# A change to a kernel

A Trainium2 kernel in raw Bass. Each change is traced through the code before it is run; then its result is given, and at the end why.

## The inputs

From the reference program:

~~~python
D_MODEL = 1024
BATCH = 1
SEQ = 1024
DEPTH = 1
CHUNK = 64
GDN_DK = 128
GDN_DV = 128
GDN_HEADS = D_MODEL // GDN_DV
GDN_QK_W = GDN_HEADS * GDN_DK
GDN_V_W = GDN_HEADS * GDN_DV
GDN_CONV = 4
GDN_CONV_W = 2 * GDN_QK_W + GDN_V_W
L2_EPS = 1e-6
RMS_EPS = 1e-6
SWA_HEAD_DIM = 64
SWA_Q_HEADS = D_MODEL // SWA_HEAD_DIM
SWA_KV_HEADS = 2
SWA_GROUP = SWA_Q_HEADS // SWA_KV_HEADS
SWA_Q_W = SWA_Q_HEADS * SWA_HEAD_DIM
SWA_KV_W = SWA_KV_HEADS * SWA_HEAD_DIM
WINDOW = 128
WIN_CHUNKS = WINDOW // CHUNK
N_BUCKETS = 32
MAX_DISTANCE = 128
PROJ_SIZES = (GDN_CONV_W, GDN_V_W, GDN_HEADS, GDN_HEADS, SWA_Q_W, SWA_KV_W, SWA_KV_W, D_MODEL, D_MODEL)
PROJ_WIDTH = sum(PROJ_SIZES)
N_GROUPS = 4
EXPERTS_PER_GROUP = 8
N_EXPERTS = N_GROUPS * EXPERTS_PER_GROUP
TOP_K = 2
EXPERT_FF = D_MODEL // 2
EXPERT_BLOCK = 256
LN_EPS = 1e-5
DEEPNORM_ALPHA = (2 * DEPTH) ** 0.25
DEEPNORM_BETA = (8 * DEPTH) ** -0.25
kernel_name = 'hybrid_gdn_swa_sink_hmoe_deepnorm_block'
~~~

The reference program's inputs, by name, type and shape:

~~~text
x: float32 [1, 1024, 1024]
c: float32 [1, 1024]
ln_in_g: float32 [1024]
ln_in_b: float32 [1024]
rel_bias: float32 [32, 16]
w_ada: float32 [1, 1024, 6144]
b_ada: float32 [1, 6144]
w_in: float32 [1, 1024, 7440]
conv_w: float32 [1, 4, 3072]
a_log: float32 [1, 8]
dt_bias: float32 [1, 8]
gdn_norm_w: float32 [1, 128]
sinks: float32 [1, 16]
w_out: float32 [1, 1024, 1024]
ln1_g: float32 [1, 1024]
ln1_b: float32 [1, 1024]
w_group: float32 [1, 1024, 4]
b_group: float32 [1, 4]
w_router: float32 [1, 1024, 32]
b_router: float32 [1, 32]
w_gate: float32 [1, 32, 1024, 512]
w_up: float32 [1, 32, 1024, 512]
w_down: float32 [1, 32, 512, 1024]
ln2_g: float32 [1, 1024]
ln2_b: float32 [1, 1024]
~~~

## The kernel

This version passes the check below. Parts that the changes do not touch are left out, as marked.

~~~python
from contextlib import ExitStack
import numpy as np
import concourse.bass as bass
from concourse import mybir
F32 = mybir.dt.float32
F16 = mybir.dt.float16
U32 = mybir.dt.uint32
I32 = mybir.dt.int32
ALU = mybir.AluOpType
ACT = mybir.ActivationFunctionType
X = mybir.AxisListType.X
P = 128
D = 1024
T = 1024
KC = D // P
TC = T // P
CHUNK = 64
H = 8
QH = 16
DH = 64
KEYS = 3 * CHUNK
# ... lines 22 to 27 left out
NB = 2 * T // P + E
# ... lines 29 to 38 left out
for _name, _w in (("ident", P), ("ones", P), ("cum", P), ("chunk_ones", P), ("half", 2 * P), ("ident_chunk", CHUNK), ("mask_t", CHUNK),
# ... lines 40 to 57 left out
def constants():
# ... lines 59 to 65 left out
    put("ones", np.ones((P, P)))
    put("cum", (same & (i <= j)) * 1.0)
    put("chunk_ones", same * 1.0)
    put("half", np.concatenate([(i < CHUNK) * np.ones((1, P)), (i >= CHUNK) * np.ones((1, P))], 1))
# ... lines 70 to 76 left out
    put("iota", j * np.ones((P, 1)))
    n = np.arange(2 * TC)[None, :]
    put("token", n // 2 * P + n % 2 * T + i + 1.0)
    put("fill", np.arange(8)[None, :] * 128.0 * np.ones((P, 1)))
# ... lines 81 to 101 left out
class Memory:
    def __init__(self, nc, ctx):
        self.nc, self.ctx, self.sems = nc, ctx, []
# ... lines 105 to 111 left out
    def sb(self, name, shape, dt=F32, ctx=None):
        return (ctx or self.ctx).enter_context(self.nc.sbuf_tensor(name, shape, dt))
    def const(self, name, rows=P):
        a, w = CONST[name]
        return self.table[0:rows, a:a + w]
# ... lines 117 to 120 left out
def prepare(nc, m, a):
    with ExitStack() as ctx:
# ... lines 123 to 127 left out
        ada_row = m.sb("ada_early_row", [1, 2 * D], ctx=ctx)
        part = m.sb("ada_early_partial", [P, 512], ctx=ctx)
# ... lines 130 to 139 left out
        vecs_t, vecs_ok, sig_ok, silu_ok, ada_mm, part_ok, row_ok, cols_mm = (m.sem(n) for n in (
            "vecs_transposed", "vecs_ready", "sig_c_ready", "silu_c_ready", "ada_summed", "ada_partial_ready", "ada_row_ready", "ada_columns"))
        var_ok, std_ok, z_ok, ada_ok, zt = m.sem("var_ready"), m.sem("std_ready"), m.sem("z_ready"), m.sem("ada_ready"), m.sem("z_transposed")
        u32_even, u32_odd, hi_ok, ut_ok = m.sem("u_float32_even"), m.sem("u_float32_odd"), m.sem("u_high_ready"), m.sem("ut_ready")
        dve_p = m.sem("dve_steps_prepare")
        ps = m.ps
# ... lines 146 to 151 left out
        def _(sp):
            sp.dma_start(m.table[:], a["table"]).then_inc(table_in, 16)
            sp.dma_start(vec_rows[:], a["vectors"]).then_inc(vecs_in, 16)
# ... lines 155 to 168 left out
        def _(pe):
            pe.wait_ge(table_in, 16)
            pe.wait_ge(vecs_in, 32)
            pe.transpose(ps[:, 0, 0:VEC_N], vec_rows[:], m.const("ident")[0:VEC_N, 0:VEC_N])
            pe.transpose(ps[:, 0, VEC_N:VEC_N + 96], conv_rows[:], m.const("ident")[0:96, 0:96]).then_inc(vecs_t, 1)
            pe.wait_ge(vecs_ok, 1)
            def ada(n):
# ... lines 176 to 179 left out
                else:
                    pe.wait_ge(part_ok, 1)
                    last = pe.matmul(ps[0:1, ROW[n], :], m.const("ones")[:, 0:1], part[:], start=True, stop=True)
                last.then_inc(ada_mm, 1)
            def columns(n):
                pe.wait_ge(row_ok, n + 1)
                for j in range(4 * n, 4 * n + 4):
                    last = pe.transpose(ps[:, 6, j:j + 1], ada_row[0:1, j * P:(j + 1) * P], m.const("ident")[0:1, 0:1])
                last.then_inc(cols_mm, 1)
            def turn(n):
# ... lines 190 to 192 left out
                for c in range(4):
                    last = pe.transpose(ps[:, 2 + n % 4, c * P:(c + 1) * P], x[:, 4 * half + c, k * P:(k + 1) * P], m.const("ident"))
# ... lines 195 to 210 left out
        def _(act):
# ... lines 212 to 215 left out
            for n in range(EARLY):
                act.wait_ge(ada_mm, n + 1)
                nc.scalar.copy(ada_row[:, n * 512:(n + 1) * 512], ps[0:1, ROW[n], :]).then_inc(row_ok, 1)
            act.wait_ge(ada_ok, 1)
# ... lines 220 to 233 left out
        def _(dve):
# ... lines 235 to 255 left out
            step(nc.vector.tensor_scalar(part[:], wada[:, EARLY - 1, 0, :], m.silu_c[:, 0:1], None, ALU.mult))
            for k in range(1, KC):
                step.settle()
                last = nc.vector.scalar_tensor_tensor(part[:], wada[:, EARLY - 1, k, :], m.silu_c[:, k:k + 1], part[:], ALU.mult, ALU.add)
# ... lines 260 to 270 left out
            nc.vector.tensor_tensor(m.mod[:, 1, :], m.mod[:, 1, :], ada[:, 0:KC], ALU.add).then_inc(ada_ok, 1)
            dve.wait_ge(ada_ok, 1)
# ... lines 273 to 284 left out
def attention(nc, m, a):
# ... lines 286 to 289 left out
    with ExitStack() as ctx:
# ... lines 291 to 311 left out
        ps, sinks = m.ps, m.small[:, 16:32]
# ... lines 313 to 318 left out
        def _(sp):
            sp.dma_start(rel[:], a["rel_bias"]).then_inc(rel_in, 16)
            for i in range(5):
# ... lines 322 to 326 left out
                else:
                    at = QB0 + (i - 1) * 2 * P
                    sp.dma_start(w_ring[:, i % 2, :, 0:2 * P], w[:, :, at:at + 2 * P]).then_inc(w_in[i % 2], 16)
# ... lines 330 to 336 left out
        def _(pe):
            def q_unit(n, first, end):
# ... lines 339 to 341 left out
                if first == 0:
# ... lines 343 to 345 left out
                    elif n in (4, 5):
                        pe.wait_ge(v_used, TC)
                    elif n >= 6:
# ... lines 349 to 355 left out
            def scores(t):
# ... lines 357 to 364 left out
                for pair in range(2):
                    j = 2 * qd + pair
                    for side, r in enumerate(side_rows):
# ... lines 368 to 370 left out
            def turn(t):
# ... lines 372 to 374 left out
                for h in range(4):
                    for s in range(2):
                        at = (h % 2) * 2 * P + s * P
                        last = pe.transpose(ps[:, 4 + h // 2, at:at + P], pr[:, t % 2, h, s * P:(s + 1) * P], m.const("ident"))
                last.then_inc(p_t, 1)
            def values(t):
# ... lines 381 to 384 left out
                for pair in range(2):
                    g = (2 * qd + pair) // 4
                    for s in range(2):
                        for side, r in enumerate(side_rows):
# ... lines 389 to 392 left out
            pe.matmul(ps[0:QH, 7, 0:320], rel[:], m.const("one_hot", BUCKETS), start=True, stop=True).then_inc(bias_mm, 1)
# ... lines 394 to 430 left out
        def _(act):
            def split_high(i):
# ... lines 433 to 435 left out
                elif i >= 3:
# ... lines 437 to 484 left out
        def _(dve):
            step = Steps(dve, dve_p)
            def split_low(i):
                dve.wait_ge(hi_ok, i + 1)
                n = WIDE if i == 0 else 2 * P
                nc.vector.scalar_tensor_tensor(w16[:, i % 2, 1, :, 0:n], w_ring[:, i % 2, :, 0:n], W_SCALE, w16[:, i % 2, 0, :, 0:n],
                                               ALU.mult, ALU.subtract).then_inc(lo_ok, 1)
            def mask(t):
                qd, c = place(t)
                dve.wait_ge(scores_mm, t + 1)
                if t >= 2:
                    dve.wait_ge(p_ok, t - 1)
                first = CHUNK if c == 0 else 0
                if c == 0:
                    step(nc.vector.memset(sp_[:, t % 2, :, 0:CHUNK], -BIG))
                for h in range(4):
                    at = (h // 2) * KEYS
                    last = nc.vector.tensor_tensor_reduce(out=sp_[:, t % 2, h, first:], in0=ps[:, h % 2, at + first:at + KEYS],
                                                          in1=bias[:, 4 * qd + h, first:], scale=1.0, scalar=-BIG, op0=ALU.add, op1=ALU.max,
                                                          accum_out=mx[:, t % 2, h:h + 1])
                last.then_inc(masked, 1)
                dve.wait_ge(masked, t + 1)
                step(nc.vector.scalar_tensor_tensor(neg_max[:, t % 2, :], mx[:, t % 2, :], -1.0, neg_sinks[:, 4 * qd:4 * qd + 4], ALU.mult, ALU.min))
                step.settle()
                nc.vector.tensor_tensor(sink_arg[:, t % 2, :], sinks[:, 4 * qd:4 * qd + 4], neg_max[:, t % 2, :], ALU.add).then_inc(max_ok, 1)
            def normalise(t):
                dve.wait_ge(exps, t + 1)
                r = rinv[:, t % 2, :]
                step(nc.vector.tensor_tensor(r, sums[:, t % 2, :], sink_exp[:, t % 2, :], ALU.add))
                step.settle()
                step(nc.vector.reciprocal(r, r))
                step.settle()
                if t >= 2:
                    dve.wait_ge(p_t, t - 1)
                nc.vector.tensor_tensor(pr[:, t % 2, :, CHUNK:CHUNK + KEYS], sp_[:, t % 2],
                                        r.rearrange("p (h o) -> p h o", o=1).to_broadcast([P, 4, KEYS]), ALU.mult).then_inc(p_ok, 1)
            def output(t):
                qd, c = place(t)
                dve.wait_ge(y_mm, t + 1)
                nc.vector.tensor_copy(m.yb[:, 2 * qd:2 * qd + 2, c * P:(c + 1) * P], ps[:, 6 + t % 2, 0:2 * P].rearrange("p (n q) -> p n q", n=2)
                                      ).then_inc(y_ok, 1)
            step(nc.vector.memset(kt[:, :, 0:CHUNK], 0.0))
            step(nc.vector.memset(vtok[:, 0, :], 0.0))
            step(nc.vector.memset(pr[:, :, :, 0:CHUNK], 0.0))
            step(nc.vector.tensor_scalar(neg_sinks[:], sinks, -1.0, None, ALU.mult))
            dve.wait_ge(bias_mm, 1)
            nc.vector.tensor_copy(rel_rows[:], ps[0:QH, 7, 0:320]).then_inc(bias_rows, 1)
            step.settle()
            dve.sem_inc(zeroed, 1)
            split_low(0)
            split_low(1)
            for c in range(TC):
                dve.wait_ge(v_mm, c + 1)
                nc.vector.tensor_scalar(vtok[:, c + 1, :], ps[:, 2 + c % 2, 0:P], 1.0 / W_SCALE, None, ALU.mult)
                nc.vector.tensor_scalar(m.ba[:, c, :], ps[:, 2 + c % 2, P:P + 16], 1.0 / W_SCALE, None, ALU.mult).then_inc(v_used, 1)
            split_low(2)
            split_low(3)
            dve.wait_ge(bias_in, 16)
            step(nc.vector.tensor_tensor(bias[:], bias[:], m.const("window").rearrange("p (o j) -> p o j", o=1).to_broadcast([P, QH, KEYS]), ALU.add))
            step.settle()
            for t in range(STEPS + 2):
                if t < STEPS:
                    mask(t)
                if 1 <= t <= STEPS:
                    normalise(t - 1)
                if t >= 2:
                    output(t - 2)
                if t == TC:
                    split_low(4)
def project(nc, m, a):
# ... lines 555 to 561 stand in the diff
        hi_ok, lo_ok = m.sem("w_qkv_high_ready"), m.sem("w_qkv_low_ready")
        raw = m.sb("conv_in", [P, 2, 4 + T], ctx=ctx)
        acc = m.sb("conv_out", [P, 2, T], ctx=ctx)
        silu = m.sb("qkv_silu", [P, 2, 2, T], ctx=ctx)
        sq = m.yb[:, 0:2, :]
# ... lines 567 to 573 stand in the diff
        ea = m.sb("exp_a_log", [P, H], ctx=ctx)
        ssq_rows = m.sb("k_square_sums_rows", [TC * H, P], ctx=ctx)
        gc_rows = m.sb("gc_rows", [TC * H, 2, P], ctx=ctx)
        inv = m.sb("k_inverse_norms", [P, 2, TC, H], ctx=ctx)
        eps = m.sb("norm_eps", [P, 1], ctx=ctx)
        tab, egl = m.tab, m.egl
        G, GC, NBETA, EKD, BG, BETA = range(6)
        ssq_in, ssq_t, root_ok, xa, beta_ok, ea_ok, y_ok, g_ok, sums_mm, exp_ok, tab_ok, gc_t, gc_row_ok, gc_out, eps_ok = (m.sem("scalars_" + n) for n in (
            "square_sums_in", "square_sums_turned", "roots", "softplus_arguments", "beta", "exp_a", "softplus_exps", "decays", "decay_sums", "exps",
            "decays_summed", "decays_turned", "decay_rows", "decay_rows_stored", "eps"))
        rows_in, z_in, z_ok, z_out = m.sem("ln_in_rows_in"), [m.sem("z_in0"), m.sem("z_in1")], m.sem("residual_ready"), [m.sem("residual_stored0"), m.sem("residual_stored1")]
        z_view = m.z_dram.rearrange("(c p) d -> p c d", p=P)
        res_view = m.res_dram.rearrange("(c p) d -> p c d", p=P)
        w_in = [m.sem("w_qkv_in0"), m.sem("w_qkv_in1")]
        mm, copied, tap_ok, conv_ok, silu_ok, sq_ok, ssq_mm, ssq_ok, zeroed, dve_p = (m.sem(n) for n in (
            "qkv_summed", "qkv_copied", "first_tap_ready", "conv_ready", "qkv_silu_ready", "squares_ready", "square_sums", "square_sums_ready",
            "project_zeroed", "dve_steps_project"))
        ada_in, part_ok, ada_mm, ada_ok = [m.sem("ada_late_in0"), m.sem("ada_late_in1")], m.sem("ada_late_partial"), m.sem("ada_late_summed"), m.sem("ada_late_row")
# ... lines 592 to 597 stand in the diff
        ada_flat = m.ada_dram.rearrange("(o r) d -> o (r d)", o=1)
        block = ctx.enter_context(nc.Block())
        @block.sync
        def _(sp):
            def load(p):
                if p >= 2:
                    sp.wait_ge(lo_ok, p - 1)
                sp.dma_start(w_ring[:, p % 2], w[:, :, p * 2 * P:(p + 1) * 2 * P]).then_inc(w_in[p % 2], 16)
# ... lines 606 to 615 stand in the diff
                        sp.wait_ge(z_out[h], 16 * c)
                    sp.dma_start(z[:, h, :], z_view[:, c, h * 512:h * 512 + 512]).then_inc(z_in[h], 16)
            load(0)
            load(1)
            load_ada(0)
            sp.dma_start(rows[:, 0, :], a["ln_in_g"].rearrange("(o d) -> o d", o=1).to_broadcast([P, D])).then_inc(rows_in, 16)
            sp.dma_start(rows[:, 1, :], a["ln_in_b"].rearrange("(o d) -> o d", o=1).to_broadcast([P, D])).then_inc(rows_in, 16)
            load_z(0)
            sp.dma_start(m.yb_dram.rearrange("n p t -> p n t"), m.yb[:]).then_inc(yb_out, 16)
# ... lines 625 to 631 stand in the diff
                    load_z(p - 3)
            load_ada(7)
            sp.wait_ge(yb_out, 16)
        @block.tensor
        def _(pe):
            def products(p):
                pe.wait_ge(lo_ok, p + 1)
                for b in range(2):
                    if p >= 1:
                        pe.wait_ge(copied, p * 2 + b - 1)
                    for half in range(2):
                        for n in range(3 * KC):
                            k, (i, j) = n // 3, PASSES[n % 3]
                            last = pe.matmul(ps[:, 2 * b + half, :], w16[:, p % 2, i, k, b * P:(b + 1) * P],
                                             m.u[:, j, k, half * 512:half * 512 + 512], start=(n == 0), stop=(n == 3 * KC - 1))
                    last.then_inc(mm, 1)
            def extras(p):
                if p in KEYED:
                    n = p - KEYED[0]
                    pe.wait_ge(sq_ok, n + 1)
                    pe.wait_ge(ssq_ok, 2 * n) if n >= 1 else pe.wait_ge(ada_ok, 4)
                    for b in range(2):
                        for half in range(2):
# ... lines 655 to 668 stand in the diff
                        last = pe.matmul(ps[:, 7, n * 64:(n + 1) * 64], lhs, tab[:, :, G, :], start=True, stop=True)
                    last.then_inc(sums_mm, 1)
                if p == 9:
                    pe.wait_ge(tab_ok, 1)
                    pe.transpose(ps[0:TC * H, 5, 0:P], sc[:, 3].rearrange("p c h -> p (c h)"), m.const("ident")).then_inc(gc_t, 1)
                    pe.wait_ge(ssq_in, 16)
                    pe.transpose(ps[:, 6, 0:TC * H], ssq_rows[:], m.const("ident")[0:TC * H, 0:TC * H]).then_inc(ssq_t, 1)
            for p in range(PAIRS):
                products(p)
                if p >= 1:
                    extras(p - 1)
            extras(PAIRS - 1)
        @block.scalar
        def _(act):
            act.wait_ge(zeroed, 1)
            def split_high(p):
                act.wait_ge(w_in[p % 2], (p // 2 + 1) * 16)
                if p >= 2:
                    act.wait_ge(mm, p * 2 - 2)
                nc.scalar.activation(w16[:, p % 2, 0], w_ring[:, p % 2], ACT.Identity, scale=W_SCALE).then_inc(hi_ok, 1)
            def copy_out(p):
                for b in range(2):
                    act.wait_ge(mm, p * 2 + b + 1)
                    if p >= 1:
                        act.wait_ge(conv_ok, p * 2 + b - 1)
                    nc.scalar.activation(raw[:, b, 4:].rearrange("p (h t) -> p h t", h=2), ps[:, 2 * b:2 * b + 2, :],
                                         ACT.Identity, scale=1.0 / W_SCALE).then_inc(copied, 1)
                    act.wait_ge(copied, p * 2 + b + 1)
                    if p >= 1:
                        act.wait_ge(silu_ok, p * 2 + b - 1)
                    n = p * 2 + b
                    nc.scalar.activation(acc[:, b, :], raw[:, b, 4:4 + T], ACT.Identity, scale=conv[:, 3, n:n + 1]).then_inc(tap_ok, 1)
            def silus(p):
                for b in range(2):
                    act.wait_ge(conv_ok, p * 2 + b + 1)
                    if p >= 2:
                        act.wait_ge(stored[p % 2][b], p // 2 * 16)
                    nc.scalar.activation(silu[:, p % 2, b, :], acc[:, b, :], ACT.Silu).then_inc(silu_ok, 1)
                if p in KEYED:
                    act.wait_ge(silu_ok, p * 2 + 2)
                    if p == KEYED[0]:
                        act.wait_ge(yb_out, 16)
                    else:
                        act.wait_ge(ssq_mm, p - KEYED[0])
                    nc.scalar.activation(sq, silu[:, p % 2], ACT.Square).then_inc(sq_ok, 1)
            def sums(p):
                n = p - KEYED[0]
                act.wait_ge(ssq_mm, n + 1)
                for b in range(2):
                    if 2 * n + b >= 1:
                        act.wait_ge(ssq_out[1 - b], (n + b) * 16)
                    nc.scalar.activation(ssq[:].rearrange("p (h t) -> p h t", h=2), ps[0:1, 4 + 2 * b:6 + 2 * b, :], ACT.Identity
                                         ).then_inc(ssq_ok, 1)
            split_high(0)
            split_high(1)
            for p in range(PAIRS):
                if 1 <= p < PAIRS - 1:
                    split_high(p + 1)
                copy_out(p)
                if p - 1 in KEYED:
                    sums(p - 1)
                silus(p)
                if p == 5:
                    nc.scalar.activation(tab[:, :, BETA, :], m.ba[:, :, 0:H], ACT.Sigmoid).then_inc(beta_ok, 1)
                    nc.scalar.activation(ea[:], m.small[:, 0:H], ACT.Exp).then_inc(ea_ok, 1)
                if p == 6:
                    act.wait_ge(xa, 2)
                    nc.scalar.activation(sc[:, 2], sc[:, 1], ACT.Exp, scale=-1.0).then_inc(y_ok, 1)
                if p == 10:
# ... lines 738 to 742 left out
                    nc.scalar.activation(egl[:].rearrange("p s c h -> p (s c h)"), ps[:, 7, 128:256], ACT.Exp).then_inc(exp_ok, 1)
# ... lines 744 to 747 left out
        def _(dve):
# ... lines 749 to 759 left out
                    dve.wait_ge(tap_ok, n + 1)
                    for t in range(3):
                        last = nc.vector.scalar_tensor_tensor(acc[:, b, :], raw[:, b, 1 + t:1 + t + T], conv[:, t, n:n + 1],
                                                              acc[:, b, :], ALU.mult, ALU.add)
                        if t < 2:
                            step(last)
                            step.settle()
                    last.then_inc(conv_ok, 1)
            def partial(n):
                to = part[:, n % 2, :]
                dve.wait_ge(ada_in[n % 2], (n // 2 + 1) * 32)
                if n >= 2:
                    dve.wait_ge(ada_mm, n - 1)
                step(nc.vector.tensor_scalar(to, wada[:, n % 2, 0, :], m.silu_c[:, 0:1], None, ALU.mult))
                for k in range(1, KC):
                    step.settle()
                    last = nc.vector.scalar_tensor_tensor(to, wada[:, n % 2, k, :], m.silu_c[:, k:k + 1], to, ALU.mult, ALU.add)
                    if k < KC - 1:
                        step(last)
                last.then_inc(part_ok, 1)
            def softplus_arguments():
                nc.vector.tensor_tensor(sc[:, 0], m.ba[:, :, H:], m.small[:, 8:16].rearrange("p (o h) -> p o h", o=1).to_broadcast([P, TC, H]),
                                        ALU.add).then_inc(xa, 1)
                dve.wait_ge(xa, 1)
                nc.vector.scalar_tensor_tensor(sc[:, 1], sc[:, 0], -1.0, sc[:, 0], ALU.mult, ALU.max).then_inc(xa, 1)
            def log_decays():
                dve.wait_ge(y_ok, 1)
                step(nc.vector.tensor_scalar(sc[:, 3], sc[:, 2], 2.0, None, ALU.add))
                step.settle()
                step(nc.vector.reciprocal(sc[:, 3], sc[:, 3]))
                step.settle()
                step(nc.vector.tensor_tensor(sc[:, 3], sc[:, 3], sc[:, 2], ALU.mult))
                step.settle()
                step(nc.vector.tensor_tensor(sc[:, 4], sc[:, 3], sc[:, 3], ALU.mult))
                step.settle()
                step(nc.vector.tensor_scalar(sc[:, 5], sc[:, 4], 1.0 / 17, None, ALU.mult))
                for n in range(15, 1, -2):
                    step.settle()
                    step(nc.vector.scalar_tensor_tensor(sc[:, 5], sc[:, 5], 1.0 / n, sc[:, 4], ALU.add, ALU.mult))
                step.settle()
                step(nc.vector.scalar_tensor_tensor(sc[:, 5], sc[:, 5], 1.0, sc[:, 3], ALU.add, ALU.mult))
                step(nc.vector.tensor_scalar(sc[:, 0], sc[:, 0], 0.0, 0.5, ALU.max, ALU.mult))
                step.settle()
                step(nc.vector.tensor_tensor(sc[:, 0], sc[:, 0], sc[:, 5], ALU.add))
                dve.wait_ge(ea_ok, 1)
                step(nc.vector.tensor_scalar(ea[:], ea[:], -2.0, None, ALU.mult))
                step.settle()
                nc.vector.tensor_tensor(tab[:, :, G, :], sc[:, 0], ea[:].rearrange("p (o h) -> p o h", o=1).to_broadcast([P, TC, H]),
                                        ALU.mult).then_inc(g_ok, 1)
            def decay_sums():
                dve.wait_ge(sums_mm, 1)
                sums = ps[:, 7, 0:128].rearrange("p (n c h) -> p n c h", n=2, c=TC)
                step(nc.vector.tensor_copy(tab[:, :, GC, :], sums[:, 0]))
                step(nc.vector.tensor_copy(sc[:, 3], sums[:, 0]))
                step.settle()
                nc.vector.tensor_tensor(sc[:, 7], sums[:, 1], tab[:, :, GC, :], ALU.subtract).then_inc(tab_ok, 1)
            def key_scalars():
                dve.wait_ge(root_ok, 1)
                step(nc.vector.reciprocal(inv[:, 0], inv[:, 0]))
                step.settle()
                dve.wait_ge(beta_ok, 1)
                step(nc.vector.tensor_tensor(tab[:, :, BETA, :], tab[:, :, BETA, :], inv[:, 0], ALU.mult))
                step.settle()
                step(nc.vector.tensor_tensor(inv[:, 1], tab[:, :, BETA, :], inv[:, 0], ALU.mult))
                step.settle()
                dve.wait_ge(exp_ok, 1)
                step(nc.vector.tensor_tensor(tab[:, :, BG, :], inv[:, 1], sc[:, 6], ALU.mult))
                step(nc.vector.tensor_scalar(tab[:, :, NBETA, :], inv[:, 1], -1.0, None, ALU.mult))
# ... lines 828 to 834 stand in the diff
                    step(nc.vector.tensor_scalar(rows[:], rows[:], ALPHA, None, ALU.mult))
                    step.settle()
                for h in range(2):
                    dve.wait_ge(z_in[h], 16 * (c + 1))
                    step(nc.vector.tensor_tensor(z[:, h, :], z[:, h, :], rows[:, 0, h * 512:h * 512 + 512], ALU.mult))
                    step.settle()
                    nc.vector.tensor_tensor(z[:, h, :], z[:, h, :], rows[:, 1, h * 512:h * 512 + 512], ALU.add).then_inc(z_ok, 1)
            split_low(0)
            split_low(1)
            for p in range(PAIRS):
# ... lines 845 to 858 stand in the diff
                if p == 7:
# ... lines 860 to 866 stand in the diff
                if 2 <= p < 2 + TC:
                    for h in range(2):
                        pool.wait_ge(z_ok, 2 * (p - 2) + h + 1)
                        pool.dma_start(res_view[:, p - 2, h * 512:h * 512 + 512], z[:, h, :]).then_inc(z_out[h], 16)
                if p - 1 in KEYED:
                    for b in range(2):
                        n = (p - 1 - KEYED[0]) * 2 + b
                        pool.wait_ge(ssq_ok, n + 1)
                        pool.dma_start(m.ssq_dram[n:n + 1, :], ssq[:]).then_inc(ssq_out[b], 16)
                if p == 9:
                    for b in range(2):
                        pool.wait_ge(ssq_out[b], 64)
                    pool.dma_start(ssq_rows[:], m.ssq_dram.rearrange("h (c p) -> (h c) p", p=P)).then_inc(ssq_in, 16)
                if p == 11:
                    pool.wait_ge(gc_row_ok, 1)
                    pool.dma_start(m.gc_dram, gc_rows[:]).then_inc(gc_out, 16)
                for b in range(2):
# ... lines 884 to 897 stand in the diff
                pool.wait_ge(ada_out[b], 16 * LATE // 2)
                pool.wait_ge(ssq_out[b], 16 * 4)
                pool.wait_ge(z_out[b], 16 * TC)
def delta_rule(nc, m, a):
    with ExitStack() as ctx:
        tiles = m.sb("qkv_tile", [P, 2, 24, P], ctx=ctx)
        gb = m.sb("decay_rows", [P, 2, H, CHUNK], ctx=ctx)
        eg = m.sb("exp_gc", [P, 2, H, P], ctx=ctx)
        wide = lambda name: m.sb(name, [P, H, P], ctx=ctx)
        chunked = lambda name: m.sb(name, [P, H, CHUNK], ctx=ctx)
        xs, ds_, dt_, ln = chunked("decay_steps"), chunked("decay_s"), chunked("decay_t"), chunked("minus_lower")
        cm, at = m.sb("level_parts", [P, 2, H, CHUNK], ctx=ctx), m.sb("attention_t", [P, 2, H, CHUNK], ctx=ctx)
        t_, tt, nsb, ttb, ttw = chunked("inverse"), chunked("inverse_t"), chunked("level_product"), chunked("inverse_t_beta"), chunked("inverse_t_gc")
        vt, kt, kd, u, vn = wide("v_rows"), wide("k_rows"), wide("k_decayed"), wide("u_rows"), wide("v_new")
        s_, sg, orow = wide("state"), wide("state_decayed"), wide("output_rows")
        wq = m.sb("w_and_q", [P, 2, H, P], ctx=ctx)
        tab, egl = m.tab, m.egl
        G, GC, NBETA, EKD, BG, BETA = range(6)
        sems = {n: m.sem("delta_" + n) for n in (
            "x_ok ds_ok dt_ok scaled_ok kk_mm qk_mm "
            "ln_ok cm_ok t0_ok tt_mm tt0_ok n_mm n_ok x_mm tt_ok t_ok at_ok tok_mm v_ok k_ok kd_ok ttb_ok ttw_ok u_mm u_ok w_mm w_ok "
            "qg_ok sg_ok v_mm vn_ok dstate_mm s_ok o_mm o_row_ok o_t o_ok dve").split()}
        S = lambda name: sems[name]
        qkv_in, gb_in, eg_in = ([m.sem(f"delta_{n}_in{side}") for side in range(2)] for n in ("qkv", "gb", "eg"))
        v_in = [m.sem(f"delta_v_in{side}") for side in range(2)]
        ps = m.ps
        rows = [slice(0, CHUNK), slice(CHUNK, P)]
        ps4 = lambda b: ps[:, b, :].rearrange("p (h t) -> p h t", h=4)
        ps8 = lambda b: ps[:, b, :].rearrange("p (h t) -> p h t", h=H)
        part4 = lambda b, half: ps[:, b, half * 256:half * 256 + 256].rearrange("p (h t) -> p h t", h=4)
        heads = lambda g: slice(4 * g, 4 * g + 4)
        at8 = lambda h: slice(h * CHUNK, (h + 1) * CHUNK)
        at4 = lambda h, half=0: slice(half * 256 + (h % 4) * CHUNK, half * 256 + (h % 4 + 1) * CHUNK)
        wide4 = lambda h: slice((h % 4) * P, (h % 4 + 1) * P)
        qkv = m.qkv_dram.rearrange("n p t -> p n t")
        gc_view = m.gc_dram.rearrange("(c h) x t -> c h x t", c=TC)
        col = lambda c, j, hs=slice(0, H): tab[:, c, j, hs].rearrange("p (h o) -> p h o", o=1)
        scalars = lambda c, j, n: col(c, j).to_broadcast([P, H, n])
        over = lambda name, k=0: m.const(name)[:, k * CHUNK:(k + 1) * CHUNK].rearrange("p (o t) -> p o t", o=1).to_broadcast([P, H, CHUNK])
        LAST = TC - 1
        block = ctx.enter_context(nc.Block())
        @block.sync
        def _(sp):
            def load_qkv(c):
                if c >= 2:
                    sp.wait_ge(S("tok_mm"), 2 * (c - 1))
                    sp.wait_ge(S("qg_ok"), c - 1)
                sp.dma_start(tiles[:, c % 2, 0:2 * H], qkv[:, 0:2 * H, c * P:(c + 1) * P]).then_inc(qkv_in[c % 2], 16)
                sp.dma_start(tiles[:, c % 2, 2 * H:], qkv[:, 2 * H:, c * P:(c + 1) * P]).then_inc(v_in[c % 2], 16)
            def load_decays(c):
                if c >= 2:
                    sp.wait_ge(S("x_ok"), c - 1)
                    sp.wait_ge(S("qg_ok"), c - 1)
                for s in range(2):
                    sp.dma_start(gb[rows[s], c % 2], gc_view[c:c + 1, :, 0, rows[s]].to_broadcast([CHUNK, H, CHUNK])).then_inc(gb_in[c % 2], 16)
                sp.dma_start(eg[:, c % 2], gc_view[c:c + 1, :, 1, :].to_broadcast([P, H, P])).then_inc(eg_in[c % 2], 16)
            load_decays(0)
            load_qkv(0)
            load_decays(1)
            load_qkv(1)
            for c in range(2, TC):
                load_decays(c)
                load_qkv(c)
        @block.tensor
        def _(pe):
            def similarities(c):
                side = c % 2
                pe.wait_ge(qkv_in[side], (c // 2 + 1) * 16)
# ... lines 966 to 973 left out
            def solutions(c):
# ... lines 975 to 983 left out
                for h in range(H):
                    for s, r in enumerate(rows):
                        last = pe.matmul(ps[:, 6 + s, at8(h)], kt[r, h, :], ttw[r, h, :], start=True, stop=True)
                last.then_inc(S("w_mm"), 1)
            def turn(c):
# ... lines 989 to 991 left out
                for g in range(2):
                    for h in range(4 * g, 4 * g + 4):
                        for r in rows:
                            last = pe.matmul(ps[r, g, at4(h)], t_[r, h, :], m.const("ident_chunk")[r, :], start=True, stop=True)
# ... lines 996 to 1022 left out
            def value_rows(c):
# ... lines 1024 to 1026 left out
                for h in range(H):
                    last = pe.transpose(ps[:, 4 + h // 4, wide4(h)], tiles[:, c % 2, 16 + h, :], m.const("ident"))
                last.then_inc(S("tok_mm"), 1)
            def key_rows(c):
                if c >= 1:
                    pe.wait_ge(S("o_ok"), c)
                for h in range(H):
                    last = pe.transpose(ps[:, 6 + h // 4, wide4(h)], tiles[:, c % 2, 8 + h, :], m.const("ident"))
                last.then_inc(S("tok_mm"), 1)
            def turn_output(c):
                pe.wait_ge(S("o_row_ok"), c * 2 + 2)
                for h in range(H):
                    last = pe.transpose(ps[:, 6 + h // 4, wide4(h)], orow[:, h, :], m.const("ident"))
# ... lines 1040 to 1051 left out
            def write_state(c, s):
# ... lines 1053 to 1060 left out
                for h in range(H):
                    last = pe.matmul(ps[rows[1 - s], 4 + 2 * s + h // 4, wide4(h)], at[r, c % 2, h, :], vn[r, h, :], start=False, stop=True,
# ... lines 1063 to 1092 left out
        def _(act):
# ... lines 1094 to 1114 left out
            def token_rows(c):
                for n, (dst, b, signal) in enumerate(((vt, 4, "v_ok"), (kt, 6, "k_ok"))):
# ... lines 1117 to 1153 left out
        def _(dve):
# ... lines 1155 to 1165 left out
            def part(c, k):
# ... lines 1167 to 1169 left out
            def lower(c):
# ... lines 1171 to 1177 left out
                part(c, 1)
# ... lines 1179 to 1182 left out
                nc.vector.tensor_tensor(at[:, c % 2], ps8(3), dt_[:], ALU.mult).then_inc(S("at_ok"), 1)
            def level(c, k):
                if k < LEVELS - 1:
                    if k == 1:
                        dve.wait_ge(S("t0_ok"), c + 1)
                    part(c, k + 1)
# ... lines 1189 to 1241 left out
        def _(pool):
# ... lines 1243 to 1246 left out
            def queries(c):
# ... lines 1248 to 1251 left out
                for s, r in enumerate(rows):
# ... lines 1253 to 1260 left out
def merge(nc, m, a):
    with ExitStack() as ctx:
# ... lines 1263 to 1269 left out
        part = m.sb("merged_part", [P, T], ctx=ctx)
# ... lines 1271 to 1278 left out
        ps = m.ps
# ... lines 1280 to 1282 left out
        merged = lambda n, part: m.o[:, bass.ds(n, 1), :].bitcast(F16).rearrange("p o t -> p (o t)")[:, part * T:(part + 1) * T]
# ... lines 1284 to 1289 left out
        def _(sp):
            def load(n, side):
                for j, first in enumerate((Z0, GA0, GB0)):
# ... lines 1293 to 1309 left out
        def _(pe):
            def norms(n):
# ... lines 1312 to 1314 left out
                for half in range(2):
                    last = pe.matmul(ps[:, 6 + half, :], m.const("ones"), sq[:, 0, half * 512:half * 512 + 512], start=True, stop=True)
# ... lines 1317 to 1381 left out
        def _(dve):
# ... lines 1383 to 1394 left out
            def gated(n, side, i):
# ... lines 1396 to 1402 left out
                nc.vector.tensor_tensor(halves(part[:]), ps2(0), halves(sig[:, 0, :]), ALU.mult).then_inc(used, 1)
                dve.wait_ge(used, n + 1)
                step(nc.vector.scalar_tensor_tensor(part[:], part[:], norm_w[:, 0:1], head(n), ALU.mult, ALU.mult))
# ... lines 1406 to 1409 left out
                step(nc.vector.tensor_tensor(part[:], part[:], sig[:, 1, :], ALU.mult))
                step.settle()
                step(nc.vector.tensor_tensor(part[:], part[:], yb[:, side, :], ALU.add))
                step.settle()
                step(nc.vector.tensor_copy(merged(n, 0), part[:]))
                step.settle()
                nc.vector.tensor_tensor(merged(n, 1), part[:], merged(n, 0), ALU.subtract).then_inc(merged_ok, 1)
# ... lines 1417 to 1436 left out
def mix(nc, m, a):
    with ExitStack() as ctx:
# ... lines 1439 to 1442 left out
        part = m.sb("mix_gated", [P, D], ctx=ctx)
# ... lines 1444 to 1459 left out
        ps = m.ps
# ... lines 1461 to 1484 left out
        def _(pe):
# ... lines 1486 to 1494 left out
            def turn(c):
# ... lines 1496 to 1498 left out
                for k in range(KC):
                    last = pe.transpose(ps[:, 4 + k // 4, (k % 4) * P:(k % 4 + 1) * P], un[:, c % 2, k * P:(k + 1) * P], m.const("ident"))
# ... lines 1501 to 1529 left out
        def _(dve):
# ... lines 1531 to 1541 left out
            for c in range(TC):
                zc, uc = z[:, c % 2, :], un[:, c % 2, :]
                dve.wait_ge(mm, c + 1)
                nc.vector.scalar_tensor_tensor(part[:].rearrange("p (h t) -> p h t", h=2), ps[:, 2 * (c % 2):2 * (c % 2) + 2, :], 1.0 / W_SCALE,
# ... lines 1546 to 1548 left out
                nc.vector.tensor_tensor(part[:], zc, part[:], ALU.add).then_inc(z_free, 1)
                dve.wait_ge(z_free, c + 1)
                for s in range(2):
                    step(nc.vector.bn_stats(stats[:, s, :], part[:, s * 512:(s + 1) * 512]))
# ... lines 1553 to 1557 left out
                nc.vector.tensor_scalar(m.z1[:, c, :], part[:], mv[:, 0:1], rstd[:, 0:1], ALU.subtract, ALU.mult).then_inc(z1_ok, 1)
# ... lines 1559 to 1573 left out
def route(nc, m, a):
    with ExitStack() as ctx:
# ... lines 1576 to 1589 left out
        row = m.sb("block_starts", [P, NB], ctx=ctx)
# ... lines 1591 to 1601 left out
        ps = m.ps
        gl, el = m.logits[:, :, 0:GROUPS], m.logits[:, :, GROUPS:]
        iota = m.const("iota")
# ... lines 1605 to 1617 left out
        def _(pe):
            pe.wait_ge(ok, 1)
            pe.matmul(ps[:, 0, 0:TC * E], m.const("before"), e32[:, 5], start=True, stop=False)
            pe.matmul(ps[:, 0, 0:TC * E], m.const("ones"), pre[:, 0:TC, :], start=False, stop=True)
            pe.matmul(ps[:, 1, 0:E], m.const("ones"), pre[:, TC, :], start=True, stop=True).then_inc(rank_mm, 1)
# ... lines 1623 to 1627 left out
        def _(act):
            nc.scalar.activation(m.ident[:], m.const("ident"), ACT.Identity)
            nc.scalar.activation(m.ident16[:], m.const("ident"), ACT.Identity)
# ... lines 1631 to 1635 left out
        def _(dve):
# ... lines 1637 to 1672 left out
            then(tt(cmp8[:], b3(cnt[:], 8), over(m.const("fill"), E), ALU.is_gt))
# ... lines 1674 to 1695 left out
            then(ts(row[:], iota[:, 0:NB], float(P), float(P), ALU.mult, ALU.add))
            then(tt(cmpb[:], b3(dst_f, NB), over(row[:], 2 * TC), ALU.is_ge))
# ... lines 1698 to 1708 left out
            for n in range(2 * TC):
# ... lines 1710 to 1712 left out
                ts(rhs[:, n % 4, 0, :], iota[:, 0:NB], blk_f[:, n:n + 1], m.const("token")[:, n:n + 1], ALU.is_equal, ALU.mult)
# ... lines 1714 to 1732 left out
def experts(nc, m, a):
    HALF = KC // 2
    with ExitStack() as ctx:
# ... lines 1736 to 1738 left out
        row = m.sb("slot_row_now", [P, 2], U32, ctx=ctx)
# ... lines 1740 to 1752 left out
        ps = m.ps
# ... lines 1754 to 1758 left out
        def split(kind, part, q):
            if kind == "down":
                return wd16[:, part, 2 * q:2 * q + 2, :].rearrange("p k n -> p (k n)")
            return w16[:, KINDS.index(kind), part, q * HALF:(q + 1) * HALF, :].rearrange("p k n -> p (k n)")
# ... lines 1763 to 1803 left out
        def _(pool):
# ... lines 1805 to 1814 left out
            def store(i, s):
# ... lines 1816 to 1820 left out
                nc.gpsimd.tensor_copy(row[:, s:s + 1], m.slot_row[:, bass.ds(n, 1)]).then_inc(S("row_ready"), 1)
# ... lines 1822 to 1824 left out
                pool.indirect_dma_start(m.y_dram, bass.IndirectOffsetOnAxis(ap=row[:, s:s + 1], axis=0), y[:, s, :], None,
# ... lines 1826 to 1840 left out
        def _(pe):
            def turn_x(i, s):
# ... lines 1843 to 1847 left out
                for part in range(2):
                    for k in range(KC):
                        g, j = k // HALF, k % HALF
                        last = pe.transpose(half16(part)[:, k * P:(k + 1) * P], xg[:, s, part, g * 512 + j:(g + 1) * 512:HALF], m.ident16[:])
                last.then_inc(S("x_turned"), 1)
            def product(j, i, s):
# ... lines 1854 to 1859 left out
                for q in range(2):
                    pe.wait_ge(lo_ok[KINDS[j] + str(q)], n + 1)
                    for k in range(q * HALF, (q + 1) * HALF):
                        for t, (wp, xp) in enumerate(PASSES):
# ... lines 1864 to 1866 left out
            def turn_h(i, s):
# ... lines 1868 to 1870 left out
                for part in range(2):
                    for k in range(FF // P):
                        g, j = k // 2, k % 2
                        last = pe.transpose(half16(GU[s])[:, (part * 4 + k) * P:(part * 4 + k + 1) * P],
                                            h16[:, s, part, g * 256 + j:(g + 1) * 256:2], m.ident16[:])
                last.then_inc(S("hidden_turned"), 1)
            def down(i, s):
# ... lines 1878 to 1883 left out
                for q in range(2):
                    pe.wait_ge(lo_ok["down" + str(q)], n + 1)
                    for half in range(2):
                        for k in range(2 * q, 2 * q + 2):
                            for t, (wp, hp) in enumerate(PASSES):
# ... lines 1889 to 2041 left out
        ps = m.ps
# ... lines 2043 to 2119 left out
def build(nc, a, out):
    with ExitStack() as ctx:
        m = Memory(nc, ctx)
        m.ps = ctx.enter_context(nc.psum_tensor("ps", [P, 8, 512], F32))
# ... lines 2124 to 2134 left out
        m.ada_dram = nc.dram_tensor("ada_scratch", (6, D), F32, kind="Internal").ap()
# ... lines 2136 to 2174 left out
def kernel(**inputs):
# ... lines 2176 to 2180 left out
    arrays["vectors"] = np.concatenate([f[k].reshape(-1, P) for k in ("c", "b_ada", "ln_in_g", "ln_in_b", "ln1_g",
# ... lines 2182 to 2192 left out
~~~

## The check

Each version is built for the chip and then run in the instruction-level simulator with its race detector on. The run must end, and the outputs must be finite and agree with the reference within bounds. A version can fail by a data race, a semaphore race, a deadlock, NaN or inf, wrong values, a read of memory that it has not written, or a refusal by the build. The simulator fills memory that was never written with NaN and refuses most reads of bytes that still belong to an earlier tile.

## Change 1, to the kernel above

~~~diff
--- before.py
+++ after.py
@@ -555,7 +555,7 @@
     PAIRS = 12
     KEYED = range(4, 8)
     LATE = 8
-    ADA_AT = {p: n for n, p in enumerate((0, 1, 2, 3, 8, 9, 10, 11))}
+    ADA_AT = {0: (0,), 1: (1,), 2: (2,), 3: (3,), 8: (4,), 9: (5,), 10: (6, 7)}
     with ExitStack() as ctx:
         w_ring = m.sb("w_qkv_ring", [P, 2, KC, 2 * P], ctx=ctx)
         w16 = m.sb("w_qkv_split", [P, 2, 2, KC, 2 * P], F16, ctx=ctx)
@@ -567,7 +567,7 @@
         ssq = m.sb("k_square_sums", [1, T], ctx=ctx)
         wada = m.sb("w_ada_ring", [P, 2, KC, 512], ctx=ctx)
         part = m.sb("ada_partial_sums", [P, 2, 512], ctx=ctx)
-        ada_row = m.sb("ada_row_piece", [1, 2, 512], ctx=ctx)
+        ada_row = m.sb("ada_row_piece", [1, 3, 512], ctx=ctx)
         rows = m.sb("ln_in_rows", [P, 2, D], ctx=ctx)
         z = m.sb("residual_half_tile", [P, 2, D // 2], ctx=ctx)
         sc = m.sb("softplus_steps", [P, 8, TC, H], ctx=ctx)
@@ -592,6 +592,8 @@
         stored = [[m.sem(f"qkv_stored{side}{b}") for b in range(2)] for side in range(2)]
         ada_out, ssq_out, yb_out = [m.sem("ada_late_stored0"), m.sem("ada_late_stored1")], [m.sem("square_sums_stored0"), m.sem("square_sums_stored1")], m.sem("attention_stored")
         ps = m.ps
+        ada_bank = lambda n: 7 if n == LATE - 1 else 4
+        ada_slot = lambda n: 2 if n == LATE - 1 else n % 2
         w = a["w_in"][0].rearrange("(k p) n -> p k n", p=P)
         w_ada = a["w_ada"][0].rearrange("(k p) n -> p k n", p=P)
         conv = m.vecs[:, VEC_N:].rearrange("p (t n) -> p t n", t=4)
@@ -606,10 +608,11 @@
             def load_ada(n):
                 if n >= 2:
                     sp.wait_ge(part_ok, n - 1)
-                    sp.wait_ge(ada_out[n % 2], 16 * (n // 2))
+                    if n < LATE - 1:
+                        sp.wait_ge(ada_out[n % 2], 16 * (n // 2))
                 at = 2 * D + n * 512
                 sp.dma_start(wada[:, n % 2], w_ada[:, :, at:at + 512]).then_inc(ada_in[n % 2], 16)
-                sp.dma_start(ada_row[:, n % 2, :], a["vectors"][8 + at // P:12 + at // P].rearrange("(o a) b -> o (a b)", o=1)).then_inc(ada_in[n % 2], 16)
+                sp.dma_start(ada_row[:, ada_slot(n), :], a["vectors"][8 + at // P:12 + at // P].rearrange("(o a) b -> o (a b)", o=1)).then_inc(ada_in[n % 2], 16)
             def load_z(c):
                 for h in range(2):
                     if c >= 1:
@@ -625,7 +628,7 @@
             load_ada(1)
             for p in range(2, PAIRS):
                 load(p)
-                n = {4: 2, 5: 3, 6: None, 9: 4, 10: 5, 11: 6}.get(p)
+                n = {4: 2, 5: 3, 6: 4, 7: 5, 11: 6}.get(p)
                 if n is not None:
                     load_ada(n)
                 if 4 <= p < 11:
@@ -655,14 +658,15 @@
                             last = pe.matmul(ps[0:1, 4 + 2 * b + half, :], m.const("ones")[:, 0:1], sq[:, b, half * 512:half * 512 + 512],
                                              start=True, stop=True)
                     last.then_inc(ssq_mm, 1)
-                if p in ADA_AT:
-                    n = ADA_AT[p]
+                for n in ADA_AT.get(p, ()):
                     pe.wait_ge(part_ok, n + 1)
-                    if n >= 1:
+                    if n == LATE - 1:
+                        pe.wait_ge(exp_ok, 1)
+                    elif n >= 1:
                         pe.wait_ge(ada_ok, n)
                     if n == 4:
                         pe.wait_ge(ssq_ok, 8)
-                    pe.matmul(ps[0:1, 4, :], m.const("ones")[:, 0:1], part[:, n % 2, :], start=True, stop=True).then_inc(ada_mm, 1)
+                    pe.matmul(ps[0:1, ada_bank(n), :], m.const("ones")[:, 0:1], part[:, n % 2, :], start=True, stop=True).then_inc(ada_mm, 1)
                 if p == 8:
                     pe.wait_ge(g_ok, 1)
                     for n, lhs in enumerate((m.const("cum"), m.const("chunk_ones"), m.const("half")[:, 0:P], m.const("half")[:, P:])):
@@ -828,7 +832,7 @@
                 step.settle()
             def row(n):
                 dve.wait_ge(ada_mm, n + 1)
-                nc.vector.tensor_tensor(ada_row[:, n % 2, :], ps[0:1, 4, :], ada_row[:, n % 2, :], ALU.add).then_inc(ada_ok, 1)
+                nc.vector.tensor_tensor(ada_row[:, ada_slot(n), :], ps[0:1, ada_bank(n), :], ada_row[:, ada_slot(n), :], ALU.add).then_inc(ada_ok, 1)
             def residual(c):
                 if c == 0:
                     dve.wait_ge(rows_in, 32)
@@ -845,14 +849,16 @@
                 if 1 <= p < PAIRS - 1:
                     split_low(p + 1)
                 if p in ADA_AT:
-                    partial(ADA_AT[p])
+                    partial(ADA_AT[p][0])
                 if 2 <= p < 2 + TC:
                     residual(p - 2)
                 if p == 11:
                     key_scalars()
                 convolve(p)
-                if p - 1 in ADA_AT:
-                    row(ADA_AT[p - 1])
+                if p == 10:
+                    partial(LATE - 1)
+                for n in ADA_AT.get(p - 1, ()):
+                    row(n)
                 if p == 5:
                     nc.vector.memset(eps[:], NORM_EPS).then_inc(eps_ok, 1)
                     softplus_arguments()
@@ -860,7 +866,6 @@
                     log_decays()
                 if p == 9:
                     decay_sums()
-            row(LATE - 1)
         @block.gpsimd
         def _(pool):
             for p in range(PAIRS):
@@ -884,14 +889,10 @@
                     n = p * 2 + b
                     pool.wait_ge(silu_ok, n + 1)
                     pool.dma_start(m.qkv_dram[n], silu[:, p % 2, b, :]).then_inc(stored[p % 2][b], 16)
-                if p - 1 in ADA_AT:
-                    n = ADA_AT[p - 1]
+                for n in ADA_AT.get(p - 1, ()):
                     pool.wait_ge(ada_ok, n + 1)
-                    pool.dma_start(ada_flat[:, 2 * D + n * 512:2 * D + (n + 1) * 512], ada_row[:, n % 2, :]).then_inc(ada_out[n % 2], 16)
+                    pool.dma_start(ada_flat[:, 2 * D + n * 512:2 * D + (n + 1) * 512], ada_row[:, ada_slot(n), :]).then_inc(ada_out[n % 2], 16)
             pool.wait_ge(gc_out, 16)
-            n = LATE - 1
-            pool.wait_ge(ada_ok, LATE)
-            pool.dma_start(ada_flat[:, 2 * D + n * 512:2 * D + (n + 1) * 512], ada_row[:, n % 2, :]).then_inc(ada_out[n % 2], 16)
             for b in range(2):
                 pool.wait_ge(stored[0][b], 8 * PAIRS)
                 pool.wait_ge(stored[1][b], 8 * PAIRS)
~~~

### Trace

1. The diff, hunk by hunk.
 - ADA_AT becomes tuples. Pieces 0 to 5 keep p = 0, 1, 2, 3, 8, 9. Pieces 6 and 7 share p = 10, where 7 was at 11.
 - ada_row grows from [1, 2, 512] to [1, 3, 512].
 - ada_bank and ada_slot are new: piece 7 uses PSUM bank 7 and slot 2, the others bank 4 and slot n % 2.
 - load_ada drops the ada_out wait for n = 7 and loads the row piece into ada_slot(n).
 - The SP schedule moves loads 4 and 5 from p = 9, 10 to p = 6, 7.
 - PE extras loops over the tuple; piece 7 waits on exp_ok in place of ada_ok.
 - row(n) uses the new slot and bank.
 - DVE runs partial(7) at p = 10 after convolve, then rows from the tuple; the trailing row(7) goes.
 - Pool stores from the tuple; its trailing store of piece 7 goes.

2. Space. `ada_row` grows from 4096 to 6144 bytes per partition, since one-row tensors still take those bytes on every partition. The printed project tensors add up to about 127 KB before the change. The persistent ones (table, u, yb and others) are allocated in lines left out, so the total cannot be formed. Growth is 2 KiB, and nothing printed shows an overflow; a small doubt remains.

3. SP, early loads. Can load_ada(4) at p = 6 overwrite live data or block? It waits `part_ok` >= 3, so partial(2) has read wada slot 0. It waits `ada_out[0]` >= 32, so stores 0 and 2 have left row slot 0. Store 2 is on pool at p = 3, after row(2) in DVE's p = 3, which needs PE extras(2) after products(3). DVE at p = 3 needs weights 3 and 4, ada piece 3 (SP p = 5) and load_z(1) (SP p = 4), all issued before SP reaches p = 6. load_ada(5) at p = 7 waits part_ok 4 and ada_out[1] 32, that is store 3 on pool at p = 4. DVE p = 4 needs weights 5 and load_z(2), both from SP p = 5. No cycle.

4. Last loads. load_ada(6) at p = 11 waits part_ok 5 (partial(4), DVE p = 8) and ada_out[0] 48 (store 4, pool p = 9). DVE waits for piece 6 only at p = 10, and pool's p = 9 depends only on DVE's p = 9 and its suppliers. Before it, load(11) wants lo_ok 10, from split_low(9) in DVE p = 8, and load_z(7) at p = 10 wants z_out 112, from residual(6) at DVE p = 8. load_ada(7) follows the loop and waits part_ok 6, from partial(5) at p = 9. All are available before DVE's p = 10 blocks.

5. Is the dropped wait needed for piece 7? The wait on ada_out[1] >= 48 protected row slot 1 from being reloaded while store 5 reads it. Piece 7 now loads slot 2, which no other piece touches. The wada slot 1 is still guarded by part_ok 6. The row in slot 2 is written by the DMA that raises ada_in[1]; partial(7) waits (3 + 1) * 32 = 128, and loads 1, 3, 5, 7 give exactly 128. row(7) comes later on the same engine, so the bytes exist.

6. Semaphore counts. Could the load of piece 7 fill the ada_in[1] >= 96 wait of partial(5)? Load 7 is issued only after part_ok 6, so that wait has already passed. For ada_out[1], stores 5 and 7 may now be in flight together. The remaining waits are 16 and 32, both passed before store 5 can exist, and the final 16 * 8 // 2 = 64. That is the full sum of stores 1, 3, 5, 7, so it cannot pass early.

7. The part buffer. partial(7) writes slot 1 after `ada_mm` >= 6, meaning the matmul of piece 5 in extras(9) has completed. partial(6) writes slot 0 after ada_mm >= 5. PE reads piece 6 after part_ok 7 and piece 7 after part_ok 8.

8. DVE p = 10 runs split_low(11), partial(6), convolve(10), partial(7), row(5). PE runs products(11) and then extras(10). Products(11) needs lo_ok 12, given at the start of DVE's p = 10, and copied up to 22 from ACT. PE piece 6 waits ada_ok 6, from row(5), which needs only ada_mm 6 from extras(9). Does partial(7) ahead of row(5) deadlock? It needs ada_mm 6 and load 7; neither needs row(5), precisely because the ada_out wait is gone. This closes.

9. Bank 7. The piece 7 matmul writes partition 0, all 512 columns, with start=True. From extras(8) on, its earlier users are the four decay-sum matmuls there, the DVE reads of columns 0:128 in decay_sums, and the ACT exponentials of 128:256. The DVE reads end by tab_ok: the copies are settled before the subtract that carries it, and PE already waited `tab_ok` at p = 9. The printed egl activation raises exp_ok, and piece 7 waits for 1. The lines before it (738 to 742) are left out; key_scalars waits the same value 1, and ScalarE is a strict FIFO according to the Trainium skill's PSUM page, so reads issued before egl precede it. That page also makes any two engines in one bank and quadrant at once an error, and these waits rule that out. Only the unseen lines could add another increment of exp_ok; no printed line does.

10. Can exp_ok arrive? ACT reaches it in its p = 10, after silus(10), which needs convolve(10). That step on DVE precedes partial(7) and depends on products(10) only. ACT's p = 11 copy_out needs products(11), which PE does before extras(10). No cycle.

11. Bank 4 for piece 6 is free by ada_ok 6, row(5) having read it. Piece 7 needs no such wait because it is elsewhere. At DVE p = 11, key_scalars waits root_ok and exp_ok, convolve(11) follows products(11), then row(6) waits ada_mm 7 and row(7) waits 8. Both matmuls are in extras(10). Row(7) reads bank 7, and no printed writer follows it in this phase.

12. Pool at p = 11: gc_row_ok, then silu_ok 23 and 24, then ada_ok 7 with the store from slot 0, and ada_ok 8 with the store from slot 2. The eighth increment comes from row(7). The removed trailing block carried only its ada_ok wait and one store, both now in the loop, so each of the eight pieces is stored once. Destination columns by n are unchanged.

13. Weighing. No ordering fault was found. The riskiest new access is the piece 7 matmul into bank 7, closed by `pe.wait_ge(exp_ok, 1)` together with the earlier tab_ok wait. Residual doubts are the unseen lines around exp_ok and the 2 KiB of SBUF. The forecast is that the version passes.

Verdict before the run: it passes the check (chance of passing: 86 in 100).

### Result

The version passed the check. It also gave the right result on a Trainium2 chip.

## Why change 1 passed

A near version deadlocked:

~~~text
DeadlockException: Deadlock detected!
simulate(): machine quiescent with 9 timeline(s) still parked — deadlock:
  Core 0: PL waits for DVE, DVE waits for SP, SP waits for PL.
  The program has branches, so an instruction said to be still to come may never run.
  Core 0: PL is stuck at I-5145 (DMACopy, kernel.py:892): ada_late_row (Sem195) is 5 and must be >= 6. DVE I-5008 (TensorTensor, kernel.py:833) would add 1, but comes 9 instructions after I-4991, where DVE is stuck; 2 more instructions would add to it.
[cut]
~~~

From that version to this one:

~~~diff
--- before.py
+++ after.py
@@ -568,5 +568,5 @@
         wada = m.sb("w_ada_ring", [P, 2, KC, 512], ctx=ctx)
         part = m.sb("ada_partial_sums", [P, 2, 512], ctx=ctx)
-        ada_row = m.sb("ada_row_piece", [1, 2, 512], ctx=ctx)
+        ada_row = m.sb("ada_row_piece", [1, 3, 512], ctx=ctx)
         rows = m.sb("ln_in_rows", [P, 2, D], ctx=ctx)
         z = m.sb("residual_half_tile", [P, 2, D // 2], ctx=ctx)
@@ -594,4 +594,5 @@
         ps = m.ps
         ada_bank = lambda n: 7 if n == LATE - 1 else 4
+        ada_slot = lambda n: 2 if n == LATE - 1 else n % 2
         w = a["w_in"][0].rearrange("(k p) n -> p k n", p=P)
         w_ada = a["w_ada"][0].rearrange("(k p) n -> p k n", p=P)
@@ -608,8 +609,9 @@
                 if n >= 2:
                     sp.wait_ge(part_ok, n - 1)
-                    sp.wait_ge(ada_out[n % 2], 16 * (n // 2))
+                    if n < LATE - 1:
+                        sp.wait_ge(ada_out[n % 2], 16 * (n // 2))
                 at = 2 * D + n * 512
                 sp.dma_start(wada[:, n % 2], w_ada[:, :, at:at + 512]).then_inc(ada_in[n % 2], 16)
-                sp.dma_start(ada_row[:, n % 2, :], a["vectors"][8 + at // P:12 + at // P].rearrange("(o a) b -> o (a b)", o=1)).then_inc(ada_in[n % 2], 16)
+                sp.dma_start(ada_row[:, ada_slot(n), :], a["vectors"][8 + at // P:12 + at // P].rearrange("(o a) b -> o (a b)", o=1)).then_inc(ada_in[n % 2], 16)
             def load_z(c):
                 for h in range(2):
@@ -831,5 +833,5 @@
             def row(n):
                 dve.wait_ge(ada_mm, n + 1)
-                nc.vector.tensor_tensor(ada_row[:, n % 2, :], ps[0:1, ada_bank(n), :], ada_row[:, n % 2, :], ALU.add).then_inc(ada_ok, 1)
+                nc.vector.tensor_tensor(ada_row[:, ada_slot(n), :], ps[0:1, ada_bank(n), :], ada_row[:, ada_slot(n), :], ALU.add).then_inc(ada_ok, 1)
             def residual(c):
                 if c == 0:
@@ -890,5 +892,5 @@
                 for n in ADA_AT.get(p - 1, ()):
                     pool.wait_ge(ada_ok, n + 1)
-                    pool.dma_start(ada_flat[:, 2 * D + n * 512:2 * D + (n + 1) * 512], ada_row[:, n % 2, :]).then_inc(ada_out[n % 2], 16)
+                    pool.dma_start(ada_flat[:, 2 * D + n * 512:2 * D + (n + 1) * 512], ada_row[:, ada_slot(n), :]).then_inc(ada_out[n % 2], 16)
             pool.wait_ge(gc_out, 16)
             for b in range(2):
~~~

The easiest place to break was DVE at p = 10, where `partial(LATE - 1)` now runs ahead of row(5). partial(7) waits for `ada_in[1]` >= 128, so it needs load_ada(7).

In the near version that load waited for `ada_out[1]` >= 16 * 3 = 48, which includes store 5. Pool issues store 5 only at `ada_ok` >= 6, and the sixth increment is row(5), queued on DVE behind partial(7). The message prints this ring as PL on DVE, DVE on SP and SP on PL, with `ada_late_row` at 5 where 6 is needed. The blocked addition comes 9 instructions after DVE's stop. That fits a wait just ahead of partial(7)'s first operation: its eight operations follow, and row(5) is the ninth instruction. The message does not name DVE's wait, so `ada_in[1]` is the likely one.

Here `if n < LATE - 1:` skips the wait. Skipping it is safe because `ada_slot(7)` is 2, a row slot that store 5 does not read. `part_ok` >= 6 still guards wada slot 1.

In bank 7, `exp_ok` >= 1 and the earlier `tab_ok` wait put the piece 7 matmul after the printed reads. The rule that decides the case comes from the code: a wait must not depend on work queued behind it on the same engine.

The trace in hindsight. The forecast was right. Step 8 decided it: load 7 no longer needs row(5), "precisely because the ada_out wait is gone". Steps 5 and 6 add why dropping the wait is safe, and the near run confirms the ring.

Step 10 is false where it says convolve(10) "depends on products(10) only". It waits for `tap_ok` 21 and 22 from ACT, and on DVE's queue it follows partial(6), which waits for `ada_in[0]` >= 128, hence load_ada(6). Step 4 shows that load free to issue, so the conclusion stands.

Steps 9 and 10 rested on left-out ACT lines around `exp_ok`. The pass settles that doubt for the checker, and also the space doubt of step 2. The correct chip run supports the result but proves no ordering there.

To carry over. When a computation is moved ahead of an older piece's final step on the same engine, follow its load's waits back through the DMA issuer and the store queue to see whether any needs that later step. If a reuse wait is dropped to break such a ring, check that the new buffer slot has no other reader and that every other reused buffer keeps its own wait.
